# A change to a kernel

A Trainium2 kernel in Tile. Each change is traced through the code before it is run; then its result is given, and at the end why.

## The inputs

From the reference program:

~~~python
D_MODEL = 2048
BATCH = 1
SEQ = 512
DEPTH = 1
HEAD_DIM = 128
A_Q_HEADS = 8
A_KV_HEADS = 2
A_GROUP = A_Q_HEADS // A_KV_HEADS
WINDOW = 128
A_BLOCK = 128
B_HEADS = 8
GRID_W = 64
WIN_H = 8
WIN_W = 16
Q_COL_BLOCK = 16
K_COL_SPAN = Q_COL_BLOCK + WIN_W
D_FF = 5632
CONV_W = 3
ROPE_THETA = 10000.0
EPS = 1e-6
NEG = -1e30
A_Q_DIM = A_Q_HEADS * HEAD_DIM
A_KV_DIM = A_KV_HEADS * HEAD_DIM
B_DIM = B_HEADS * HEAD_DIM
IN_SPLITS = [A_Q_DIM, A_KV_DIM, A_KV_DIM, B_DIM, B_DIM, B_DIM, D_MODEL, D_MODEL]
IN_COLS = sum(IN_SPLITS)
kernel_name = "hybrid_window_gqa_natten_convglu"
_drawn_inputs = setup_inputs
def setup_inputs(seed: int = 0) -> dict:
    key = jax.random.key(seed)
    ks = jax.random.split(key, 20)
    f32 = jnp.float32
    def nrm(k, shape, scale):
        return jax.random.normal(k, shape, f32) * scale
    L = DEPTH
    return {
        "x": jax.random.normal(ks[0], (BATCH, SEQ, D_MODEL), f32),
        "norm_mix": 1.0 + nrm(ks[1], (L, D_MODEL), 0.02),
        "w_in": nrm(ks[2], (L, D_MODEL, IN_COLS), D_MODEL ** -0.5),
        "a_q_norm": 1.0 + nrm(ks[3], (L, HEAD_DIM), 0.02),
        "a_k_norm": 1.0 + nrm(ks[4], (L, HEAD_DIM), 0.02),
        "a_sink": nrm(ks[5], (L, A_Q_HEADS), 0.5),
        "b_q_norm": 1.0 + nrm(ks[6], (L, HEAD_DIM), 0.02),
        "b_k_norm": 1.0 + nrm(ks[7], (L, HEAD_DIM), 0.02),
        "b_rpb": nrm(ks[8], (L, B_HEADS, 2 * WIN_H - 1, 2 * WIN_W - 1), 0.1),
        "w_branch_a": nrm(ks[9], (L, A_Q_DIM, D_MODEL), A_Q_DIM ** -0.5),
        "w_branch_b": nrm(ks[10], (L, B_DIM, D_MODEL), B_DIM ** -0.5),
        "w_out": nrm(ks[11], (L, D_MODEL, D_MODEL), D_MODEL ** -0.5),
        "norm_ffn": 1.0 + nrm(ks[12], (L, D_MODEL), 0.02),
        "w_up": nrm(ks[13], (L, D_MODEL, 2 * D_FF), D_MODEL ** -0.5),
        "conv_w": nrm(ks[14], (L, CONV_W, 2 * D_FF), CONV_W ** -0.5),
        "conv_b": nrm(ks[15], (L, 2 * D_FF), 0.01),
        "w_down": nrm(ks[16], (L, D_FF, D_MODEL), D_FF ** -0.5),
    }
def setup_inputs(seed=0):
    import zlib
    import numpy as np
    out = dict(_drawn_inputs(seed))
    spreads = {}
    factors = {'norm_mix': 8.0,
     'a_q_norm': 8.0,
     'a_k_norm': 8.0,
     'a_sink': 8.0,
     'b_q_norm': 8.0,
     'b_k_norm': 8.0,
     'b_rpb': 6.726,
     'norm_ffn': 3.904,
     'conv_b': 7.769}
    for name, (base, spread) in spreads.items():
        noise = np.random.default_rng([zlib.crc32(name.encode()), seed]).standard_normal(out[name].shape)
        drawn = base * np.exp(spread * noise) if base else spread * noise
        out[name] = __import__('jax').numpy.asarray(drawn.astype(out[name].dtype))
    for name, factor in factors.items():
        out[name] = (out[name] * factor).astype(out[name].dtype)
    return out
~~~

## The kernel

This version passes the check below. Parts that the changes do not touch are left out, as marked.

~~~python
import math
from collections import deque
from contextlib import ExitStack
from functools import partial
import concourse.bass as bass
import concourse.tile as tile
from concourse import mybir
from concourse.masks import make_identity
from concourse._compat import with_exitstack
F32 = mybir.dt.float32
F32R = mybir.dt.float32r
AF = mybir.ActivationFunctionType
ALU = mybir.AluOpType
AX = mybir.AxisListType
PSUM = bass.MemoryType.PSUM
P = 128
D = 2048
S = 512
NT = S // P
KD = D // P
D_FF = 5632
HD = 128
EPS = 1e-6
ISQ = 1.0 / math.sqrt(HD)
KEPT = (("gffn", 16), ("conv_w", 264), ("conv_b", 88))
SMALLS = (("gqb", 1), ("gkb", 1), ("sink", 8), ("gqa", 128), ("gka", 128),
          ("cos", 256), ("sin", 256), ("mask_a", 384), ("mask_b", 112))
N_SLOTS, N_P, N_TR, AHEAD = 56, 8, 4, 400
FILL, EDGE = 124, 120
ATTENTION_RATE, RATE = 1.25, 3
READY = (2, 4, 6, 9, 12, 15, 16, 16)
C_QA, C_KVA, C_QB, C_KB, C_VB, C_GA, C_GB = 0, 1024, 1536, 2560, 3584, 4608, 6656
@with_exitstack
def trunk_kernel(
    ctx: ExitStack,
    tc: tile.TileContext,
    x_t, w_in, w_branch_a, w_branch_b, w_out, w_up, w_down,
    norm_mix, small_in, bias_b,
    out,
):
    nc = tc.nc
    pool = lambda name, bufs, **kw: ctx.enter_context(tc.tile_pool(name=name, bufs=bufs, **kw))
    const = pool("const", 1)
    small = pool("small", 4)
    fill = pool("fill", 1)
    big = pool("big", 1)
    pool("edge", 1, side="right").tile([P, EDGE], F32, tag="edge", name="edge")
    wst_ctx, att_ctx, f_ctx = ExitStack(), ExitStack(), ExitStack()
    wst = {"p": wst_ctx.enter_context(tc.tile_pool(name="wst", bufs=3, reuse_waits="tile"))}
    attp = lambda name, bufs, **kw: att_ctx.enter_context(tc.tile_pool(name=name, bufs=bufs, **kw))
    att = attp("att", 1, side="right")
    tmp = {"p": attp("tmp", 1, side="right"), "n": 4}
    banks = {
        "mm": attp("pmm", 4, space=PSUM),
        "tr": attp("ptr", N_TR, space=PSUM),
    }
    def slot(dt=F32):
        return big.tile([P, S], dt, tag="s", name="s", bufs=N_SLOTS)
    def scratch():
        return tmp["p"].tile([P, S], F32, tag="t", name="t", bufs=tmp["n"])
    def bank(tag):
        return banks[tag].tile([P, S], F32, tag=tag, name=tag)
    def dma(dst, src):
        tc.keep_in_program_order(nc.sync.dma_start(dst, src))
    def mm(o, l, r, start, stop):
        nc.tensor.matmul(o, l, r, start=start, stop=stop, skip_group_check=True)
    gmix = const.tile([P, KD], F32, tag="gmix", name="gmix")
    dma(gmix, norm_mix)
    warm = const.tile([P, 1], F32, tag="warm", name="warm")
    nc.vector.memset(warm, 0.0)
    nc.scalar.activation(warm, warm, AF.Square)
    ident = const.tile([P, P], F32, tag="ident", name="ident")
    make_identity(nc, ident)
    mhalf = const.tile([P, 16], F32, tag="mhalf", name="mhalf")
    nc.gpsimd.memset(mhalf, -0.5)
    ones = const.tile([P, P], F32, tag="ones", name="ones")
    nc.gpsimd.memset(ones, 1.0)
    nsink = const.tile([P, 8], F32, tag="nsink", name="nsink")
    n_kept = sum(width for _, width in KEPT)
    smalls = const.tile([P, n_kept], F32, tag="smalls", name="smalls")
    fill.tile([P, FILL], F32, tag="fill", name="fill")
    masks = att.tile([P, 1280], F32, tag="masks", name="masks")
    part = {}
    for held, names in ((smalls, KEPT), (masks, SMALLS)):
        at = 0
# ... lines 86 to 93 left out
    def load_smalls():
        dma(smalls, small_in[:, :n_kept])
        dma(masks[:, :small_in.shape[1] - n_kept], small_in[:, n_kept:])
        nc.vector.tensor_scalar(nsink, sink_s, -1.0, None, op0=ALU.mult)
    steps, units, queue = [], [], deque()
    at = {"load": 0, "sums": 0, "prep": 0, "use": 0}
    def step(layout, w, cols, acts, evac, k0=0, nk=KD, before=None, pre=None, post=None, rate=RATE):
        width = sum(n for _, n in cols)
        kpb = 1024 // width
        steps.append(partial(
            run_step, layout, kpb, width, nk, acts, evac, before, pre, post, rate))
        for k in range(0, nk, kpb):
            units.append(Plain(w, k0 + k, kpb, cols))
    class Plain:
        def __init__(self, w, k, kpb, cols):
            self.w, self.k, self.kpb, self.cols = w, k, kpb, cols
        def load(self, pieces=1):
            kpb = self.kpb
            self.raw = wst["p"].tile([P, 1024], F32, tag="raw", name="raw", bufs=3)
            view, c0 = self.raw.rearrange("p (a n) -> p a n", a=kpb), 0
            for c, n in self.cols:
                for a in range(0, kpb, kpb // pieces):
                    b = a + kpb // pieces
                    dma(
                        view[:, a:b, c0:c0 + n],
                        self.w[(self.k + a) * P:(self.k + b) * P, c:c + n].rearrange(
                            "(a p) n -> p a n", p=P))
                c0 += n
        def prep(self, *between, pieces=1):
            self.load(pieces)
            for work in between:
                work()
            hi = wst["p"].tile([P, 1024], F32R, tag="hi", name="hi", bufs=2)
            lo = wst["p"].tile([P, 1024], F32R, tag="lo", name="lo", bufs=2)
            n = 1024 // pieces
            for c in range(0, 1024, n):
                nc.scalar.copy(hi[:, c:c + n], self.raw[:, c:c + n])
                nc.vector.tensor_tensor(
                    lo[:, c:c + n], self.raw[:, c:c + n], hi[:, c:c + n].bitcast(F32),
                    ALU.subtract)
            self.hi = hi.rearrange("p (a n) -> p a n", a=self.kpb)
            self.lo = lo.rearrange("p (a n) -> p a n", a=self.kpb)
    def prep_to(n, between=(), **kw):
        for u in units[at["prep"]:n + 1]:
            if isinstance(u, Product) and u.first > ffn.get("limit", -1):
                break
            u.prep(*between, **kw)
            between = ()
            at["prep"] += 1
        for work in between:
            work()
    def advance(*between):
        prep_to(at["use"] + 1, between)
        for phase, d in (("sums", 2), ("load", 4)):
            while at[phase] < len(products_) and products_[at[phase]].ready(phase, at["use"] + d):
                getattr(products_[at[phase]], phase)()
                at[phase] += 1
        make_early()
    def next_unit():
        u = units[at["use"]]
        at["use"] += 1
        return u
    def run_queued(n):
        with tc.high_priority(offset=AHEAD):
            for _ in range(min(n, len(queue))):
                queue.popleft()()
    def run_step(layout, kpb, width, nk, acts, evac, before, pre, post, rate):
        if pre:
            pre()
        outs = width // P if layout == "f" else NT
        ps = [bank("mm") for _ in range(outs)]
        for kb in range(nk // kpb):
            if before:
                before(kb)
            u = next_unit()
            hi, lo = u.hi, u.lo
            advance()
            run_queued(int((kb + 1) * rate) - int(kb * rate))
            for o in range(outs):
                for a in range(kpb):
                    k = kb * kpb + a
                    ah, al = acts[k]
                    c = slice(o * P, (o + 1) * P)
                    if layout == "f":
                        lh, ll, rh, rl = hi[:, a, c], lo[:, a, c], ah, al
                    else:
                        lh, ll, rh, rl = ah[:, c], al[:, c], hi[:, a], lo[:, a]
                    dst = ps[o] if layout == "f" else ps[o][:, :width]
                    mm(dst, lh, rh, k == 0, False)
                    mm(dst, lh, rl, False, False)
                    mm(dst, ll, rh, False, k == nk - 1)
        for o in range(outs):
# ... lines 186 to 188 left out
    last = {}
    def split(src, alloc=slot, g=None):
        hi, lo = alloc(F32R), alloc(F32R)
        if g is None:
            nc.scalar.copy(hi, src)
            nc.vector.tensor_tensor(lo, src, hi.bitcast(F32), ALU.subtract)
        else:
            last["act"] = nc.scalar.activation(hi, src, AF.Copy, scale=g).ins
            last["dve"] = nc.vector.scalar_tensor_tensor(
                lo, src, g, hi.bitcast(F32), op0=ALU.mult, op1=ALU.subtract).ins
        return hi, lo
    def rs_from(ss, n, count):
        nc.vector.tensor_scalar(ss, ss, 1.0 / count, EPS, op0=ALU.mult, op1=ALU.add)
        nc.gpsimd.tensor_tensor(ss, ss, mhalf[:, :n], ALU.pow)
    def square_sum(name, k, src):
        if k == 0:
            sq = sums[name] = tmp["p"].tile([P, S], F32, tag="sq", name="sq", bufs=1)
            nc.scalar.activation(sq, src, AF.Square)
        else:
            one = scratch()
            nc.scalar.activation(one, src, AF.Square)
            nc.vector.tensor_tensor(sums[name], sums[name], one, ALU.add)
    def row_factor(name):
        sq, b = sums[name], bank("tr" if "tr" in banks else "mm")
        for t in range(NT):
            nc.tensor.matmul(b[:, t:t + 1], sq[:, t * P:(t + 1) * P], ones[:, :1],
                             start=True, stop=True)
        rs = const.tile([P, NT], F32, tag="rs" + name, name="rs")
        nc.vector.tensor_scalar(rs, b[:, :NT], 1.0 / D, EPS, op0=ALU.mult, op1=ALU.add)
        nc.gpsimd.tensor_tensor(rs, rs, mhalf[:, :NT], ALU.pow)
        for t in range(NT):
            dg = scratch()[:, :P]
            nc.vector.tensor_scalar(dg, ident, rs[:, t:t + 1], None, op0=ALU.mult)
            nc.tensor.matmul(b[:, t * P:(t + 1) * P], ones, dg, start=True, stop=True)
        row = const.tile([P, S], F32, tag="row", name="row")
        nc.scalar.copy(row, b)
        return rs, row
    hT, h2T, rows, sums = [], [], {}, {}
    xt, squared = [], []
    def load_xT(n):
        for k in range(len(xt), len(xt) + n):
            xt.append(slot())
            dma(xt[k], x_t[k * P:(k + 1) * P])
    def first_loads():
        load_xT(1)
        hT.append(split(xt[0], g=gmix[:, :1]))
        prep_to(0, pieces=2)
        load_xT(1)
        prep_to(1)
        load_xT(4)
    def split_hT(kb):
        done = len(hT)
        for k in range(done, READY[kb]):
            hT.append(split(xt[k], g=gmix[:, k:k + 1]))
        load_xT(min(READY[min(kb + 3, 7)] , KD) - len(xt))
        if kb == 5:
            load_smalls()
        with tc.issue_after(last["act"]), tc.issue_after(last["dve"]):
            for k in range(len(squared), done):
                squared.append(square_sum("m", k, xt[k]))
        if kb == 7:
            rows["rs"], rows["m"] = row_factor("m")
    def head_square(ps, nh, t, sums):
        raw = att.tile([P, 4, HD], F32, tag="qr", name="qr", bufs=5)
        nc.scalar.activation(raw[:, :nh], ps[:, :nh * HD].rearrange("p (h d) -> p h d", d=HD),
                             AF.Copy, scale=rows["rs"][:, t:t + 1])
        sq = scratch().rearrange("p (h d) -> p h d", d=HD)
        nc.scalar.activation(sq[:, :nh], raw[:, :nh], AF.Square)
        rs = sums[:, t, :nh]
        nc.vector.tensor_reduce(rs, sq[:, :nh], AX.X, ALU.add)
        rs_from(rs, nh, HD)
        return raw
    def head_norm(raw, nh, t, sums):
        nc.vector.tensor_tensor(
            raw[:, :nh], raw[:, :nh],
            sums[:, t, :nh].unsqueeze(2).to_broadcast([P, nh, HD]), ALU.mult)
    def rotary(raw, nh, g, t):
        nc.vector.tensor_tensor(
            raw[:, :nh], raw[:, :nh], g.unsqueeze(1).to_broadcast([P, nh, HD]), ALU.mult)
        r4 = raw.rearrange("p h (two f) -> p h two f", two=2)[:, :nh]
        a = scratch().rearrange("p (h two f) -> p h two f", two=2, f=HD // 2)[:, :nh]
        b = scratch().rearrange("p (h two f) -> p h two f", two=2, f=HD // 2)[:, :nh]
        cs = cos_s[:, t].unsqueeze(1).unsqueeze(1).to_broadcast([P, nh, 2, HD // 2])
        sn = sin_s[:, t].unsqueeze(1).unsqueeze(1).to_broadcast([P, nh, 2, HD // 2])
        nc.vector.tensor_tensor(a, r4, cs, ALU.mult)
        nc.vector.tensor_tensor(b, r4, sn, ALU.mult)
        nc.vector.tensor_tensor(r4[:, :, 0], a[:, :, 0], b[:, :, 1], ALU.subtract)
        nc.vector.tensor_tensor(r4[:, :, 1], a[:, :, 1], b[:, :, 0], ALU.add)
    def heads_T(tiles, h, g=None, grid=False):
        b = bank("tr")
        bv = b.rearrange("p (j r c) -> p r j c", j=4, r=8)
        for t in range(NT):
            o = bv[:, 2 * t:2 * t + 2] if grid else b[:, t * P:(t + 1) * P]
            nc.tensor.transpose(o, tiles[t][:, h], ident)
        return split(b, g=g)
    def row_heads(cols, nh, rotate, finish, on_evac=None, then=(), **kw):
        tiles, sums, res = [None] * NT, small.tile([P, NT, 4], F32, tag="rq", name="rq", bufs=3), [None] * nh
        def evac(t, ps):
            if on_evac:
                on_evac(t, ps)
            tiles[t] = head_square(ps, nh, t, sums)
        def rows_of(t):
            head_norm(tiles[t], nh, t, sums)
            if rotate is not None:
                rotary(tiles[t], nh, rotate, t)
        def head(h):
            res[h] = finish(tiles, h)
        def post():
            queue.extend(partial(rows_of, t) for t in range(NT))
            queue.extend(partial(head, h) for h in range(nh))
            queue.extend(then)
        step("t", w_in, cols, hT, evac, post=post, rate=ATTENTION_RATE, **kw)
        return res
    def split_rows(vh, vl, ps, rs):
        nc.scalar.activation(vh, ps, AF.Copy, scale=rs)
        nc.vector.scalar_tensor_tensor(
            vl, ps, rs, vh.bitcast(F32), op0=ALU.mult, op1=ALU.subtract)
    def v_b(pair):
        raws, res = [], [None] * 2
        def evac(m, ps):
            v = att.tile([P, S], F32, tag="v", name="v", bufs=4)
            nc.scalar.copy(
                v.rearrange("p (j r c) -> p j r c", j=4, r=8),
                ps.rearrange("p (r j c) -> p j r c", j=4, r=8))
            raws.append(v)
        def head(h):
            v = raws[h].rearrange("p (j r c) -> p j r c", j=4, r=8)
            nc.vector.tensor_tensor(
                v, v, rows["m"].rearrange("p (r j c) -> p j r c", j=4, r=8), ALU.mult)
            b = bank("tr")
            for j in range(4):
                nc.tensor.transpose(
                    b[:, j * P:(j + 1) * P], raws[h][:, j * P:(j + 1) * P], ident)
            res[h] = split(b)
        step("f", w_in, [(C_VB + pair * 256, 256)], hT, evac,
             post=lambda: queue.extend(partial(head, h) for h in range(2)),
             rate=ATTENTION_RATE)
        return res
    def kq_b(pair, v):
        def finish(tiles, h):
            return heads_T(tiles, h, gqb if h < 2 else gkb, grid=True)
        def run(i):
            behind(attention_b(pair * 2 + i, res[i], res[2 + i], v[i]))
        res = row_heads(
            [(C_QB + pair * 256, 256), (C_KB + pair * 256, 256)], 4, None, finish,
            then=[partial(run, 0), partial(run, 1)] + [behind] * (pair == 3))
    def kv_a(**kw):
        vh, vl = [], []
        def evac_v(t, ps):
            if t % 2 == 0:
                vh.append(slot(F32R))
                vl.append(slot(F32R))
            half = slice((t % 2) * 256, (t % 2) * 256 + 256)
            split_rows(vh[-1][:, half], vl[-1][:, half], ps[:, 256:], rows["rs"][:, t:t + 1])
        k = row_heads([(C_KVA, 512)], 2, gka, heads_T, on_evac=evac_v, **kw)
        return k, (vh, vl)
    def q_a(half, k, v):
        def run(i):
            behind(attention_a(half * 4 + i, res[i], k, v))
        res = row_heads([(C_QA + half * 512, 512)], 4, gqa, heads_T,
                        then=[partial(run, i) for i in range(4)])
    pending = []
    def behind(finish=None):
        if pending:
            pending.pop()()
        if finish:
            pending.append(finish)
    def attention(dst, q, k, v_at, add_bias, sink_h=None, grid=False):
        nm = small.tile([P, 4], F32, tag="nm", name="nm")
        sm = small.tile([P, 4], F32, tag="sm", name="sm")
        pr, spans = [], []
        for j in range(4):
# ... lines 361 to 368 left out
            s = att.tile([P, 384], F32, tag="p", name="p", bufs=N_P)
# ... lines 370 to 379 left out
        if sink_h is not None:
            es = small.tile([P, 4], F32, tag="es", name="es")
            nc.scalar.activation(es, nm, AF.Exp, bias=sink_s[:, sink_h:sink_h + 1])
            nc.vector.tensor_tensor(sm, sm, es, ALU.add)
        rc = small.tile([P, 4], F32, tag="rc", name="rc")
# ... lines 385 to 389 left out
    def attention_out(dst, pr, spans, v_at, grid):
        acc = bank("tr")
        for kt in range(4):
# ... lines 393 to 399 left out
            ph = att.tile([P, 384], F32R, tag="ph", name="ph", bufs=2)
            pl = att.tile([P, 384], F32R, tag="pl", name="pl", bufs=2)
# ... lines 402 to 408 left out
        res = att.tile([P, S], F32, tag="o", name="o", bufs=2)
# ... lines 410 to 416 left out
    def attention_b(h, q, k, v):
        bias = att.tile([P, 384], F32, tag="bias", name="bias", bufs=2)
        dma(bias, bias_b[:, h * 384:(h + 1) * 384])
        def add_bias(j, k0, n, ps, s):
            off = (k0 - j + 1) * P
            m0, nt = ((0, 2), (32, 3), (32, 3), (80, 2))[j]
            nc.vector.scalar_tensor_tensor(
                s, ps, ISQ, bias[:, off:off + n], op0=ALU.mult, op1=ALU.add)
            s4 = s.rearrange("p (i r c) -> p i r c", i=nt, c=16)
            msk = mb[:, m0:m0 + nt * 16].rearrange("p (i c) -> p i c", c=16)
            nc.vector.tensor_tensor(
                s4, s4, msk.unsqueeze(2).to_broadcast([P, nt, 8, 16]), ALU.add)
        return attention(
            out_b[h], q, k,
            lambda kt: (v[0][:, kt * P:(kt + 1) * P], v[1][:, kt * P:(kt + 1) * P]),
            add_bias, grid=True)
    def attention_a(h, q, k, v):
        g = h // 4
        def add_bias(j, k0, n, ps, s):
            off = (k0 - j + 1) * P
            nc.vector.scalar_tensor_tensor(
                s, ps, ISQ, ma[:, off:off + n], op0=ALU.mult, op1=ALU.add)
        def v_at(kt):
            c = (kt % 2) * 256 + g * P
            return v[0][kt // 2][:, c:c + P], v[1][kt // 2][:, c:c + P]
        return attention(out_a[h], q, k[g], v_at, add_bias, sink_h=h)
    dram = pool("dram", 1, space=bass.MemoryType.DRAM)
    out_a = [dram.tile([P, S], F32, name=f"out_a{h}") for h in range(8)]
    out_b = [dram.tile([P, S], F32, name=f"out_b{h}") for h in range(8)]
    ka, va = kv_a(before=split_hT, pre=first_loads)
    q_a(0, ka, va)
    v = v_b(0)
    q_a(1, ka, va)
    for pair in range(4):
        kq_b(pair, v)
        if pair < 3:
            v = v_b(pair + 1)
    ffn, products_, early, made = {}, [], deque(), deque()
    keep = tc.keep_in_program_order
    class Product:
        def __init__(self, w, first, kept, turn):
            self.w, self.first, self.turn = w, first, turn
            self.kept = dram.tile([P, 4, 256], F32, name=f"sums{first}") if kept else None
            self.made = False
        def ready(self, phase, n):
            return "f" in ffn and not early and self.first <= n
        def load(self):
            f = self.f = ffn["f"].tile([P, 7, 256], F32, tag="f", name="f", bufs=4)
            dma(f[:, 0:2], self.w[:, :, 0])
            dma(f[:, 2], self.w[:, 1, 1])
            if self.made:
                dma(f[:, 3:], self.kept)
            else:
                dma(f[:, 6], self.w[:, 0, 1])
        def sums(self):
            if not self.made:
                f = self.f
                keep(nc.vector.tensor_tensor(
                    f[:, 3:5], f[:, 2::-2], f[:, 6].unsqueeze(1).to_broadcast([P, 2, 256]),
                    ALU.add))
                keep(nc.vector.tensor_tensor(f[:, 5], f[:, 4], f[:, 2], ALU.add))
                keep(nc.vector.tensor_tensor(f[:, 6], f[:, 5], f[:, 1], ALU.add))
        def store(self):
            nc.gpsimd.dma_start(self.kept, self.f[:, 3:])
            self.made = True
        def prep(self, *between):
            self.parts = []
            for b, (tag, n) in enumerate((("a", 4), ("b", 3))):
                if between:
                    between[b]()
                at = 28 if self.turn else 16
                hi, lo = (
                    ffn["w"].tile(
                        [P, n * 256 + 32], F32R, tag=f"{half}{tag}{self.first % 2}",
                        name="w" + half, bufs=1)[:, at:at + n * 256].rearrange(
                            "p (f n) -> p f n", f=n)
                    for half in "hl")
                f = self.f[:, 4 * b:4 * b + n]
                keep(nc.scalar.copy(hi, f))
                keep(nc.vector.tensor_tensor(lo, f, hi.bitcast(F32), ALU.subtract))
                self.parts += [(hi[:, i], lo[:, i]) for i in range(n)]
            for work in between[2:]:
                work()
    def make_early():
        if "f" not in ffn or not early:
            return
        made.append(0)
        if len(made) % 5 == 0:
            return
        n = len(made) - len(made) // 5 - 1
        for move, i in (("store", n - 2), ("sums", n - 1), ("load", n)):
            if 0 <= i < len(early):
                getattr(early[i], move)()
        if n - 2 == len(early) - 1:
            early.clear()
    def quad(tag):
        return ffn["q"].tile([P, 2, S], F32, tag=tag, name=tag, bufs=2)
    def forms(src):
        y = src.rearrange("p j (t n) -> p (j t) n", t=2)
        one, two = (scratch().rearrange("p (t n) -> p t n", t=2) for _ in range(2))
        t = one[:, 0], one[:, 1], two[:, 0], two[:, 1]
        nc.vector.tensor_tensor(
            one, y[:, 3::-3], y[:, 1].unsqueeze(1).to_broadcast([P, 2, 256]), ALU.subtract)
        nc.vector.tensor_tensor(t[2], t[0], y[:, 0], ALU.add)
        nc.vector.tensor_tensor(t[3], t[2], y[:, 2], ALU.subtract)
        res = []
        for v in (y[:, 0], y[:, 2], t[3], t[1], t[0], t[2], y[:, 3]):
            o = slot(F32R)
            nc.scalar.copy(o[:, :256], v)
            nc.vector.tensor_tensor(o[:, 256:], v, o[:, :256].bitcast(F32), ALU.subtract)
            res.append(o)
        return res
    def products(w, c, acts, evac, before=None, kept=()):
        def run():
            ps = []
            for i in range(8):
                if before:
                    before(i)
                u = next_unit()
                for f, (wh, wl) in enumerate(u.parts):
                    if i == 0:
                        ps.append(bank("mm"))
                    a = acts[i][f]
                    for m in range(2):
                        o, s = ps[f][:, m * 256:(m + 1) * 256], slice(m * P, (m + 1) * P)
                        mm(o, wh[:, s], a[:, :256], i == m == 0, False)
                        mm(o, wh[:, s], a[:, 256:], False, False)
                        mm(o, wl[:, s], a[:, :256], False, i == 7 and m == 1)
                advance(*(combine(ps, evac) if i == 7 else ()))
                run_queued(1)
        steps.append(run)
        v = w.rearrange("(d b p) (h n) -> d p b h n", b=2, p=P, h=2)
        for i in range(8):
            u = Product(v[i, :, :, :, c:c + 256], len(units), i in kept, i == 0)
            units.append(u)
            products_.append(u)
            if i in kept:
                early.append(u)
    def combine(ps, evac):
        q1, q2, q4, q5, q7, q6, q3 = [p.rearrange("p (m n) -> p m n", m=2) for p in ps]
        v = lambda: scratch().rearrange("p (m n) -> p m n", m=2)
        top, low, p1, v2 = quad("u"), quad("u"), v(), v()
        left, right = slice(0, 256), slice(256, 512)
        add = lambda *args: keep(nc.vector.tensor_tensor(*args))
        def one():
            keep(nc.scalar.copy(p1, q1))
            add(top[:, :, left], q2, p1, ALU.add)
            keep(nc.scalar.copy(low[:, :, left], q4))
            keep(nc.scalar.copy(low[:, :, right], q5))
        def two():
            add(v2, p1, q6, ALU.subtract)
            add(p1, v2, low[:, :, right], ALU.add)
            keep(nc.vector.scalar_tensor_tensor(
                v2, q7, -1.0, v2, op0=ALU.mult, op1=ALU.subtract))
            add(top[:, :, right], q3, p1, ALU.add)
        def three():
            both = low.rearrange("p m (t n) -> p m t n", t=2)
            add(both, v2.unsqueeze(2).to_broadcast([P, 2, 2, 256]), both, ALU.subtract)
            evac(top, low)
        return one, two, three
    def end_attention():
        run_queued(len(queue))
        behind()
        att_ctx.close()
        ffn["q"] = pool("q", 2, side="right")
        tmp["p"], tmp["n"] = pool("tmp2", 1, side="right"), 3
        ffn["f"] = f_ctx.enter_context(tc.tile_pool(name="f", bufs=4, side="right"))
        banks.clear()
        banks["mm"] = pool("pmm2", 8, space=PSUM)
    ra, sg, merged, oa, ob = {}, {}, [None] * KD, [], []
    def gates(c0, base, evac, **kw):
        step("f", w_in, [(c0 + base * P, 512)], hT, lambda m, ps: evac(base + m, ps), **kw)
    def branch(w, m0, acts, evac, **kw):
        step("f", w, [(m0 * P, 512)], acts, lambda m, ps: evac(m0 + m, ps), nk=8, **kw)
    def sigmoid(m, ps, s):
        nc.vector.tensor_tensor(s, ps, rows["m"], ALU.mult)
        nc.scalar.activation(s, s, AF.Sigmoid)
    half = {}
    def slot_of(tag):
        if tag is None:
            return slot()
        if tag not in half:
            half[tag] = quad(tag)
            return half[tag][:, 0]
        return half.pop(tag)[:, 1]
    def gate_first(store):
        def evac(m, ps):
            tag = ({2: "u", 3: "o"} if store is sg else {2: "a"}).get(m // 4)
            store[m] = slot_of(tag)
            sigmoid(m, ps, store[m])
        return evac
    def gate_after(m, ps):
        s = scratch()
        sigmoid(m, ps, s)
        nc.vector.tensor_tensor(ra[m], ra[m], s, ALU.mult)
    def evac_a(m, ps):
        if m < 12:
            nc.vector.tensor_tensor(ra[m], ps, ra[m], ALU.mult)
        else:
            ra[m] = slot()
            nc.scalar.copy(ra[m], ps)
    def evac_b(m, ps):
        s, r = sg[m], ra[m]
        nc.vector.tensor_tensor(s, ps, s, ALU.mult)
        nc.vector.tensor_tensor(r, r, s, ALU.add)
        merged[m] = split(r)
    def load_parts(src):
        hi, lo = slot(F32R), slot(F32R)
        dma(lo.bitcast(F32), src)
        return hi, lo
    def split_parts(hi, lo):
        raw = lo.bitcast(F32)
        nc.scalar.copy(hi, raw)
        nc.vector.tensor_tensor(lo, raw, hi.bitcast(F32), ALU.subtract)
    def split_out(dst, src):
        for o in src:
            dst.append(load_parts(o))
            split_parts(*dst[-1])
    for blk in range(2):
        gates(C_GA, blk * 4, gate_first(ra))
    def load_a():
        end_attention()
        oa.extend(load_parts(o) for o in out_a)
    def before_gate(kb):
        if kb >= 4:
            for parts in oa[2 * kb - 8:2 * kb - 6]:
                split_parts(*parts)
# ... lines 644 to 646 left out
    gates(C_GA, 12, gate_after)
    def before_b(kb):
        if kb >= 4:
            split_out(ob, out_b[2 * kb - 8:2 * kb - 6])
# ... lines 651 to 654 left out
    x2, h2, scaled = [None] * KD, {}, {}
    total = [dram.tile([P, 2, S], F32, name=f"total{j}") for j in range(KD // 2)]
    def scale_pair(j):
        scaled[j] = quad("a")
        for i in range(2):
            m = 2 * j + i
            nc.scalar.activation(scaled[j][:, i], x2[m], AF.Copy, scale=gffn[:, m:m + 1])
    def form_pair(j):
        if j not in scaled:
            scale_pair(j)
        h2[j] = forms(scaled.pop(j))
    def project_out(n):
        def pre():
            for m in range(4 * n, 4 * n + 4):
                x2[m] = slot()
                dma(x2[m], x_t[m * P:(m + 1) * P])
        def before(kb):
            if n == 1 and kb in (2, 5):
                form_pair(0 if kb == 2 else 1)
            if n == 2 and kb == 3:
                scale_pair(2)
                scale_pair(3)
            if n == 3 and kb in (2, 4, 6, 7):
                form_pair({2: 2, 4: 3, 6: 4, 7: 5}[kb])
            if n == 3 and kb == 7:
                wst_ctx.close()
                ffn["w"] = ctx.enter_context(tc.tile_pool(name="w", bufs=2, reuse_waits="tile"))
                ffn["limit"] = at["use"] + 1
        def evac(o, ps):
            m = 4 * n + o
            nc.vector.tensor_tensor(x2[m], ps, x2[m], ALU.add)
            nc.gpsimd.dma_start(total[m // 2][:, m % 2], x2[m])
            square_sum("f", m, x2[m])
        def post():
            if n == 3:
                ffn["limit"] = len(units)
                prep_to(at["use"] + 1)
                form_pair(6)
                form_pair(7)
        step("f", w_out, [(n * 512, 512)], merged, evac, pre=pre, before=before, post=post)
    for n in range(4):
        project_out(n)
    pairs_ff = D_FF // 256
    act = [dram.tile([P, 2, S], F32, name=f"act{j}") for j in range(pairs_ff)]
    def scale(u):
        keep(nc.vector.tensor_tensor(
            u, u, rows["f"].unsqueeze(1).to_broadcast([P, 2, S]), ALU.mult))
    class Conv:
        def __init__(self, u, idx):
            self.u, self.idx = u, idx
        def middle(self):
            u, self.o, first = self.u, quad("o"), quad("a")
            for m in range(2):
                i = self.idx + m
                keep(nc.scalar.activation(
                    self.o[:, m], u[:, m], AF.Identity, bias=cb[:, i:i + 1], scale=cw[:, i, 1:2]))
                keep(nc.scalar.activation(first[:, m], u[:, m], AF.Copy, scale=cw[:, i, 0:1]))
            nc.gpsimd.dma_start(self.o[:, :, 1:], first[:, :, :S - 1], accum_op=ALU.add)
        def last(self):
            third = quad("a")
            for m in range(2):
                keep(nc.scalar.activation(
                    third[:, m], self.u[:, m], AF.Copy, scale=cw[:, self.idx + m, 2:3]))
            nc.gpsimd.dma_start(self.o[:, :, :S - 1], third[:, :, 1:], accum_op=ALU.add)
    parts = [range(pairs_ff // 2), range(pairs_ff // 2, pairs_ff)]
    acts = [[], []]
    wait = lambda: None
    unfinished = deque([wait, wait])
    def up(s):
        def evac(gate, val):
            g, v = Conv(gate, 2 * s), Conv(val, 44 + 2 * s)
            def silu():
                keep(nc.scalar.activation(g.o, g.o, AF.Silu))
            def out_part():
                keep(nc.vector.tensor_tensor(v.o, g.o, v.o, ALU.mult))
                nc.gpsimd.dma_start(act[s], v.o)
            before, after = unfinished.popleft(), unfinished.popleft()
            queue.extend((
                wait, lambda: (before(), scale(gate)), after, lambda: (g.middle(), g.last()),
                partial(scale, val), v.middle, wait, v.last))
            unfinished.extend((silu, out_part))
        def before(i):
            if s == 0 and i == 5:
                rows["f"] = row_factor("f")[1]
            if s == pairs_ff - 1 and i >= 1:
                load_act(0, i - 1)
                split_act(0, i - 2)
            if s == pairs_ff - 1 and i == 6:
                f_ctx.close()
                wst["p"] = ctx.enter_context(
                    tc.tile_pool(name="wst2", bufs=3, side="right", reuse_waits="tile"))
        products(w_up, s * 256, h2, evac, before=before,
                 kept=range(8) if s in (0, pairs_ff - 1) else (2, 3, 7))
    def load_act(part, n):
        for i in range(2 * (0 <= n < len(parts[part]))):
            acts[part].append(load_parts(act[parts[part][n]][:, i]))
    def split_act(part, n):
        for hi, lo in acts[part][2 * max(n, 0):2 * n + 2]:
            raw = lo.bitcast(F32)
            keep(nc.scalar.copy(hi, raw))
            keep(nc.vector.tensor_tensor(lo, raw, hi.bitcast(F32), ALU.subtract))
    def down(part, n):
        held = []
        def before(kb):
            if part == n == 0:
                load_act(0, kb + 7)
                split_act(0, kb + 6)
                if kb == 9:
                    queue.extend(unfinished)
            if part == 0 and n == 3:
                load_act(1, kb)
                split_act(1, kb - 1)
            if part == 1 and n == 0 and kb == 0:
                split_act(1, len(parts[0]) - 1)
            if kb == 8:
                for j in range(2):
                    held.append(quad("u"))
                    dma(held[j], total[2 * n + j])
        def evac(o, ps):
            m, x = 4 * n + o, held[o // 2]
            nc.vector.tensor_tensor(x[:, o % 2], ps, x[:, o % 2], ALU.add)
            if part == 0:
                if o % 2:
                    nc.gpsimd.dma_start(total[m // 2], x)
            else:
                nc.scalar.dma_start(out[m * P:(m + 1) * P], x[:, o % 2])
        step("f", w_down, [(n * 512, 512)], acts[part], evac, k0=2 * parts[part][0],
             nk=2 * len(parts[part]), before=before, rate=1)
    for s in range(pairs_ff):
        up(s)
    for part in range(2):
        for n in range(4):
            down(part, n)
    for st in steps:
        st()
def kernel(**inputs):
    import numpy as np
# ... lines 792 to 794 left out
    f = np.float32
    cols = lambda v: np.ascontiguousarray(v.reshape(-1, P).T)
    rep = lambda v: np.ascontiguousarray(np.broadcast_to(v.reshape(1, -1), (P, v.size)))
    half = HD // 2
    inv = (10000.0 ** (-np.arange(half) * (2.0 / HD))).astype(f)
    ang = (np.arange(S, dtype=f)[:, None] * inv[None, :]).astype(np.float64)
    tab = lambda v: np.ascontiguousarray(
        v.astype(f).reshape(NT, P, half).transpose(1, 0, 2))
    qi, ki = np.arange(P)[:, None], np.arange(384)[None, :] - P
    mask_a = np.where(np.abs(qi - ki) <= 128, 0.0, -1e30).astype(f)
    def col_mask(j, t0, t1):
        qc = 16 * j + np.arange(P)[:, None] % 16
        kc = 16 * t0 + np.arange(16 * (t1 - t0))[None, :]
        cs = np.clip(qc - 8, 0, 48)
        return np.where((kc >= cs) & (kc < cs + 16), 0.0, -1e30)
    mask_b = np.concatenate(
        [col_mask(0, 0, 2), col_mask(1, 0, 3), col_mask(3, 2, 4)], axis=1).astype(f)
    rq, cq = np.arange(P) // 16, np.arange(P) % 16
    dr = np.arange(8)[None, None, :, None] - rq[:, None, None, None] + 7
    dc = np.clip(16 * (np.arange(3)[None, :, None, None] - 1)
                 + np.arange(16)[None, None, None, :] - cq[:, None, None, None] + 15, 0, 30)
    bias_b = a["b_rpb"][0][:, dr, dc].transpose(1, 0, 2, 3, 4).reshape(P, 8 * 384)
    smalls = {
# ... lines 818 to 837 left out
    args = [nc.dram_tensor(n, v.shape, mybir.dt.from_np(v.dtype), kind="ExternalInput").ap()
            for n, v in arrays.items()]
    args.append(nc.dram_tensor("out_x", (D, S), F32, kind="ExternalOutput").ap())
# ... lines 841 to 845 left out
~~~

## The check

Each version is built for the chip and then run in the instruction-level simulator with its race detector on. The run must end, and the outputs must be finite and agree with the reference within bounds. A version can fail by a data race, a semaphore race, a deadlock, NaN or inf, wrong values, a read of memory that it has not written, or a refusal by the build. The simulator fills memory that was never written with NaN and refuses most reads of bytes that still belong to an earlier tile. Tile gives a tile its slot at its first write; tiles of one tag take their slots in the order in which the code first writes them, while other ready work may be reordered; a deadlock over slots is found when the kernel is built.

## Change 1, to the kernel above

~~~diff
--- before.py
+++ after.py
@@ -45,7 +45,7 @@
     fill = pool("fill", 1)
     big = pool("big", 1)
     pool("edge", 1, side="right").tile([P, EDGE], F32, tag="edge", name="edge")
-    wst_ctx, att_ctx, f_ctx = ExitStack(), ExitStack(), ExitStack()
+    wst_ctx, att_ctx = ExitStack(), ExitStack()
     wst = {"p": wst_ctx.enter_context(tc.tile_pool(name="wst", bufs=3, reuse_waits="tile"))}
     attp = lambda name, bufs, **kw: att_ctx.enter_context(tc.tile_pool(name=name, bufs=bufs, **kw))
     att = attp("att", 1, side="right")
@@ -148,7 +148,6 @@
             while at[phase] < len(products_) and products_[at[phase]].ready(phase, at["use"] + d):
                 getattr(products_[at[phase]], phase)()
                 at[phase] += 1
-        make_early()
     def next_unit():
         u = units[at["use"]]
         at["use"] += 1
@@ -451,34 +450,27 @@
         kq_b(pair, v)
         if pair < 3:
             v = v_b(pair + 1)
-    ffn, products_, early, made = {}, [], deque(), deque()
+    ffn, products_ = {}, []
     keep = tc.keep_in_program_order
     class Product:
-        def __init__(self, w, first, kept, turn):
-            self.w, self.first, self.turn = w, first, turn
-            self.kept = dram.tile([P, 4, 256], F32, name=f"sums{first}") if kept else None
-            self.made = False
+        def __init__(self, w, first, adder, turn):
+            self.w, self.first, self.adder, self.turn = w, first, adder, turn
         def ready(self, phase, n):
-            return "f" in ffn and not early and self.first <= n
+            return "f" in ffn and self.first <= n
         def load(self):
             f = self.f = ffn["f"].tile([P, 7, 256], F32, tag="f", name="f", bufs=4)
             dma(f[:, 0:2], self.w[:, :, 0])
             dma(f[:, 2], self.w[:, 1, 1])
-            if self.made:
-                dma(f[:, 3:], self.kept)
+            dma(f[:, 6], self.w[:, 0, 1])
+        def sums(self):
+            f, add = self.f, lambda *args: keep(self.adder.tensor_tensor(*args, ALU.add))
+            if self.adder is nc.vector:
+                add(f[:, 3:5], f[:, 2::-2], f[:, 6].unsqueeze(1).to_broadcast([P, 2, 256]))
             else:
-                dma(f[:, 6], self.w[:, 0, 1])
-        def sums(self):
-            if not self.made:
-                f = self.f
-                keep(nc.vector.tensor_tensor(
-                    f[:, 3:5], f[:, 2::-2], f[:, 6].unsqueeze(1).to_broadcast([P, 2, 256]),
-                    ALU.add))
-                keep(nc.vector.tensor_tensor(f[:, 5], f[:, 4], f[:, 2], ALU.add))
-                keep(nc.vector.tensor_tensor(f[:, 6], f[:, 5], f[:, 1], ALU.add))
-        def store(self):
-            nc.gpsimd.dma_start(self.kept, self.f[:, 3:])
-            self.made = True
+                add(f[:, 3], f[:, 2], f[:, 6])
+                add(f[:, 4], f[:, 0], f[:, 6])
+            add(f[:, 5], f[:, 4], f[:, 2])
+            add(f[:, 6], f[:, 5], f[:, 1])
         def prep(self, *between):
             self.parts = []
             for b, (tag, n) in enumerate((("a", 4), ("b", 3))):
@@ -497,39 +489,31 @@
                 self.parts += [(hi[:, i], lo[:, i]) for i in range(n)]
             for work in between[2:]:
                 work()
-    def make_early():
-        if "f" not in ffn or not early:
-            return
-        made.append(0)
-        if len(made) % 5 == 0:
-            return
-        n = len(made) - len(made) // 5 - 1
-        for move, i in (("store", n - 2), ("sums", n - 1), ("load", n)):
-            if 0 <= i < len(early):
-                getattr(early[i], move)()
-        if n - 2 == len(early) - 1:
-            early.clear()
     def quad(tag):
         return ffn["q"].tile([P, 2, S], F32, tag=tag, name=tag, bufs=2)
-    def forms(src):
+    def form_sums(src):
         y = src.rearrange("p j (t n) -> p (j t) n", t=2)
         one, two = (scratch().rearrange("p (t n) -> p t n", t=2) for _ in range(2))
         t = one[:, 0], one[:, 1], two[:, 0], two[:, 1]
-        nc.vector.tensor_tensor(
-            one, y[:, 3::-3], y[:, 1].unsqueeze(1).to_broadcast([P, 2, 256]), ALU.subtract)
-        nc.vector.tensor_tensor(t[2], t[0], y[:, 0], ALU.add)
-        nc.vector.tensor_tensor(t[3], t[2], y[:, 2], ALU.subtract)
+        keep(nc.vector.tensor_tensor(
+            one, y[:, 3::-3], y[:, 1].unsqueeze(1).to_broadcast([P, 2, 256]), ALU.subtract))
+        keep(nc.vector.tensor_tensor(t[2], t[0], y[:, 0], ALU.add))
+        keep(nc.vector.tensor_tensor(t[3], t[2], y[:, 2], ALU.subtract))
+        return y, one, two
+    def forms(src):
+        y, one, two = form_sums(src)
         res = []
-        for v in (y[:, 0], y[:, 2], t[3], t[1], t[0], t[2], y[:, 3]):
+        for v in (y[:, 0], y[:, 2], two[:, 1], one[:, 1], one[:, 0], two[:, 0], y[:, 3]):
             o = slot(F32R)
             nc.scalar.copy(o[:, :256], v)
             nc.vector.tensor_tensor(o[:, 256:], v, o[:, :256].bitcast(F32), ALU.subtract)
             res.append(o)
         return res
-    def products(w, c, acts, evac, before=None, kept=()):
+    def products(w, pairs, acts, evac, before=None, on_vector=()):
+        n = len(pairs)
         def run():
             ps = []
-            for i in range(8):
+            for i in range(n):
                 if before:
                     before(i)
                 u = next_unit()
@@ -541,17 +525,15 @@
                         o, s = ps[f][:, m * 256:(m + 1) * 256], slice(m * P, (m + 1) * P)
                         mm(o, wh[:, s], a[:, :256], i == m == 0, False)
                         mm(o, wh[:, s], a[:, 256:], False, False)
-                        mm(o, wl[:, s], a[:, :256], False, i == 7 and m == 1)
-                advance(*(combine(ps, evac) if i == 7 else ()))
+                        mm(o, wl[:, s], a[:, :256], False, i == n - 1 and m == 1)
+                advance(*(combine(ps, evac) if i == n - 1 else ()))
                 run_queued(1)
         steps.append(run)
-        v = w.rearrange("(d b p) (h n) -> d p b h n", b=2, p=P, h=2)
-        for i in range(8):
-            u = Product(v[i, :, :, :, c:c + 256], len(units), i in kept, i == 0)
+        for i in range(n):
+            u = Product(
+                w[pairs[i]], len(units), nc.vector if i in on_vector else nc.gpsimd, i == 0)
             units.append(u)
             products_.append(u)
-            if i in kept:
-                early.append(u)
     def combine(ps, evac):
         q1, q2, q4, q5, q7, q6, q3 = [p.rearrange("p (m n) -> p m n", m=2) for p in ps]
         v = lambda: scratch().rearrange("p (m n) -> p m n", m=2)
@@ -580,7 +562,7 @@
         att_ctx.close()
         ffn["q"] = pool("q", 2, side="right")
         tmp["p"], tmp["n"] = pool("tmp2", 1, side="right"), 3
-        ffn["f"] = f_ctx.enter_context(tc.tile_pool(name="f", bufs=4, side="right"))
+        ffn["f"] = pool("f", 4, side="right")
         banks.clear()
         banks["mm"] = pool("pmm2", 8, space=PSUM)
     ra, sg, merged, oa, ob = {}, {}, [None] * KD, [], []
@@ -695,7 +677,7 @@
     for n in range(4):
         project_out(n)
     pairs_ff = D_FF // 256
-    act = [dram.tile([P, 2, S], F32, name=f"act{j}") for j in range(pairs_ff)]
+    act = [dram.tile([P, 8, 256], F32, name=f"act{j}") for j in range(pairs_ff)]
     def scale(u):
         keep(nc.vector.tensor_tensor(
             u, u, rows["f"].unsqueeze(1).to_broadcast([P, 2, S]), ALU.mult))
@@ -709,80 +691,89 @@
                 keep(nc.scalar.activation(
                     self.o[:, m], u[:, m], AF.Identity, bias=cb[:, i:i + 1], scale=cw[:, i, 1:2]))
                 keep(nc.scalar.activation(first[:, m], u[:, m], AF.Copy, scale=cw[:, i, 0:1]))
-            nc.gpsimd.dma_start(self.o[:, :, 1:], first[:, :, :S - 1], accum_op=ALU.add)
+            keep(nc.gpsimd.dma_start(
+                self.o[:, :, 1:], first[:, :, :S - 1], accum_op=ALU.add))
         def last(self):
             third = quad("a")
             for m in range(2):
                 keep(nc.scalar.activation(
                     third[:, m], self.u[:, m], AF.Copy, scale=cw[:, self.idx + m, 2:3]))
-            nc.gpsimd.dma_start(self.o[:, :, :S - 1], third[:, :, 1:], accum_op=ALU.add)
-    parts = [range(pairs_ff // 2), range(pairs_ff // 2, pairs_ff)]
-    acts = [[], []]
+            keep(nc.gpsimd.dma_start(
+                self.o[:, :, :S - 1], third[:, :, 1:], accum_op=ALU.add))
+    parts = [range(7), range(7, 14), range(14, pairs_ff)]
+    acts = [[], [], []]
     wait = lambda: None
-    unfinished = deque([wait, wait])
+    unfinished = deque([wait, wait, wait])
+    def load_act(part, n):
+        if 0 <= n < len(parts[part]):
+            tiles = [slot(F32R) for _ in range(7)]
+            for o, i in zip(tiles, (0, 2, 7, 5, 4, 6, 3)):
+                dma(o[:, 256:].bitcast(F32), act[parts[part][n]][:, i])
+            acts[part].append(tiles)
+    def split_act(part, n):
+        if 0 <= n < len(parts[part]):
+            for o in acts[part][n]:
+                hi, lo = o[:, :256], o[:, 256:]
+                keep(nc.scalar.copy(hi, lo.bitcast(F32)))
+                keep(nc.vector.tensor_tensor(
+                    lo, lo.bitcast(F32), hi.bitcast(F32), ALU.subtract))
+    def next_part(part, n):
+        load_act(part, n)
+        split_act(part, n - 2)
     def up(s):
         def evac(gate, val):
             g, v = Conv(gate, 2 * s), Conv(val, 44 + 2 * s)
+            made = []
             def silu():
                 keep(nc.scalar.activation(g.o, g.o, AF.Silu))
             def out_part():
                 keep(nc.vector.tensor_tensor(v.o, g.o, v.o, ALU.mult))
-                nc.gpsimd.dma_start(act[s], v.o)
-            before, after = unfinished.popleft(), unfinished.popleft()
+                made.extend(form_sums(v.o))
+            def store():
+                y, one, two = made
+                dma(act[s][:, 0:4], y)
+                dma(act[s][:, 4:6], one)
+                dma(act[s][:, 6:8], two)
+            one, two, three = (unfinished.popleft() for _ in range(3))
             queue.extend((
-                wait, lambda: (before(), scale(gate)), after, lambda: (g.middle(), g.last()),
-                partial(scale, val), v.middle, wait, v.last))
-            unfinished.extend((silu, out_part))
+                wait, lambda: (one(), scale(gate)), two,
+                lambda: (three(), g.middle(), scale(val)), v.middle, wait, g.last, v.last))
+            unfinished.extend((silu, out_part, store))
         def before(i):
             if s == 0 and i == 5:
                 rows["f"] = row_factor("f")[1]
-            if s == pairs_ff - 1 and i >= 1:
-                load_act(0, i - 1)
-                split_act(0, i - 2)
-            if s == pairs_ff - 1 and i == 6:
-                f_ctx.close()
-                wst["p"] = ctx.enter_context(
-                    tc.tile_pool(name="wst2", bufs=3, side="right", reuse_waits="tile"))
-        products(w_up, s * 256, h2, evac, before=before,
-                 kept=range(8) if s in (0, pairs_ff - 1) else (2, 3, 7))
-    def load_act(part, n):
-        for i in range(2 * (0 <= n < len(parts[part]))):
-            acts[part].append(load_parts(act[parts[part][n]][:, i]))
-    def split_act(part, n):
-        for hi, lo in acts[part][2 * max(n, 0):2 * n + 2]:
-            raw = lo.bitcast(F32)
-            keep(nc.scalar.copy(hi, raw))
-            keep(nc.vector.tensor_tensor(lo, raw, hi.bitcast(F32), ALU.subtract))
+            if s == pairs_ff - 1:
+                next_part(0, i - 1)
+        view = w_up.rearrange("(d b p) (h n) -> d p b h n", b=2, p=P, h=2)
+        products(view[:, :, :, :, s * 256:(s + 1) * 256], range(KD // 2), h2, evac,
+                 before=before, on_vector=(0, 5) if s else ())
     def down(part, n):
         held = []
-        def before(kb):
-            if part == n == 0:
-                load_act(0, kb + 7)
-                split_act(0, kb + 6)
-                if kb == 9:
-                    queue.extend(unfinished)
-            if part == 0 and n == 3:
-                load_act(1, kb)
-                split_act(1, kb - 1)
-            if part == 1 and n == 0 and kb == 0:
-                split_act(1, len(parts[0]) - 1)
-            if kb == 8:
+        def before(i):
+            if n == 0:
+                next_part(part, 7 + i)
+            if part == 0 and n == 1 and i == 1:
+                queue.extend(unfinished)
+            if part < 2 and n == 3:
+                next_part(part + 1, i)
+            if part == 2 and i == 4:
                 for j in range(2):
-                    held.append(quad("u"))
+                    held.append(quad("ao"[j]))
                     dma(held[j], total[2 * n + j])
-        def evac(o, ps):
-            m, x = 4 * n + o, held[o // 2]
-            nc.vector.tensor_tensor(x[:, o % 2], ps, x[:, o % 2], ALU.add)
-            if part == 0:
-                if o % 2:
-                    nc.gpsimd.dma_start(total[m // 2], x)
-            else:
-                nc.scalar.dma_start(out[m * P:(m + 1) * P], x[:, o % 2])
-        step("f", w_down, [(n * 512, 512)], acts[part], evac, k0=2 * parts[part][0],
-             nk=2 * len(parts[part]), before=before, rate=1)
+        def evac(*results):
+            for j, r in enumerate(results):
+                if part < 2:
+                    keep(nc.gpsimd.dma_start(total[2 * n + j], r, accum_op=ALU.add))
+                else:
+                    keep(nc.vector.tensor_tensor(r, r, held[j], ALU.add))
+                    nc.scalar.dma_start(
+                        out.rearrange("(j m p) n -> j p m n", m=2, p=P)[2 * n + j], r)
+        view = w_down.rearrange("(d b p) (s h n) -> s d p b h n", b=2, p=P, s=4, h=2)
+        products(view[n], parts[part], acts[part], evac, before=before,
+                 on_vector=(0,) if n in (0, 3) else (0, 3))
     for s in range(pairs_ff):
         up(s)
-    for part in range(2):
+    for part in range(3):
         for n in range(4):
             down(part, n)
     for st in steps:
~~~

### Trace

**Step 1. The hunks in order.**
- `f_ctx` goes. Pool `f` (tag `f`, 4 bufs of [P,7,256]) now stays open to the end, and `wst2` is never opened.
- `make_early`, `kept`, `store`, `early` and `made` go. Every Product loads three quarters of its weights and forms the sums on Pool or on VectorE (`adder`).
- `forms` is split into `form_sums` (two scratch tiles, kept) and the copies.
- `products` takes `pairs`, so its length is `n = len(pairs)` instead of 8. `combine` runs at `i == n - 1`.
- `act` becomes [P,8,256] per pair in DRAM. `parts` has three ranges of 7, 7 and 8 pairs.
- `load_act` takes seven slots of tag `s` per pair, and `split_act` splits in place.
- `up`: `unfinished` holds three entries, and the queue items are rearranged.
- `down` now uses `products`, with `combine` and its `u` quads. It accumulates into `total` by DMA, and `held` uses tags `a` and `o`.

**Step 2. Layout of `act`.** `store` writes `y` at 0:4, `one` at 4:6 and `two` at 6:8. `load_act` reads `(0, 2, 7, 5, 4, 6, 3)`, which is y0, y2, two1, one1, one0, two0, y3. `forms` lists `y[:, 0], y[:, 2], two[:, 1], one[:, 1], one[:, 0], two[:, 0], y[:, 3]`. The two orders agree.

**Step 3. Are there enough `s` slots?** `h2` holds 8×7 = 56 slots, all of them. In up(21), `next_part(0, i - 1)` loads pair 0 at i=1, after the matmuls of unit 0 have been written, so the slots of `h2[0]` can be released. Pair 6 loads at i=7 into the slots of `h2[6]`. In down(0,3), i=0 uses the slots of `h2[7]`, and i=1 those of `acts[0][0]`, whose last reader was the unit before. For part 2, pair 7 loads in down(2,0) at i=0, into the slots of `acts[1][6]`. Splits trail loads by two: up(21) splits 0 to 4, and down(0,0) splits 5 at i=0 and 6 at i=1, each before its use. For part 2, pair 7 is split at i=2. This holds.

**Step 4. The f tiles.** After an advance with unit index `use`, units to `use+1` are prepared and units to `use+4` loaded, so three are live, against 4 bufs. At the last `w_out` unit (first product F), the limit lets only F be prepared, and F+1 to F+4 are live: four. Sums run to `use+2` before the next prep needs them. `f[:, 3]`, `f[:, 4]`, `f[:, 5]` and `f[:, 6]` are written in that order, and `f[:, 6]` is read by the first two before it is overwritten. The Pool operands are all SBUF fp32, which respects the Trainium skill's PSUM page, by which Pool cannot touch PSUM.

**Step 5. Are the activations stored before their loads?** Evac of s puts `silu`, `out_part` and `store` in `unfinished`, evac s+1 pops them, and they run in up(s+2) at i=0, 1, 2. For s=20 they run in down(0,0); for s=21 they are queued in down(0,1) at i=1. Part 0 (0 to 6) loads in up(21), part 1 in down(0,3), part 2 in down(1,3) and, its last pair, in down(2,0). All stores come earlier.

**Step 6. Tag `o`.** In up(s+1), `three()` (the store of the older `v.o`) precedes `g.middle` within one item, and `v.middle` comes in the next. Two bufs suffice in that order.

**Step 7. Tag `u` through an ordinary `up`.** Each `combine` asks for `top, low, p1, v2 = quad("u"), quad("u"), v(), v()`, and `u` has 2 bufs. So a new pair of `u` tiles needs the old gate and val released. Within a unit the order is matmuls, then `advance(*(combine(ps, evac) if i == n - 1 else ()))`, then `run_queued(1)`.

Evac s appends eight items at i=7. The `run_queued(1)` of that same unit pops the first (`wait`). In up(s+1):
- i=0: `one` and `scale(gate)`.
- i=1: `two`.
- i=2: `three`, `g.middle`, `scale(val)`.
- i=3: `v.middle`.
- i=4: `wait`.
- i=5: `g.last`.
- i=6: `v.last`.

The combine of up(s+1) is at i=7, after the last read of `val`. With eight units this closes exactly, with one unit to spare.

**Step 8. Does the same count hold for down(0,0)?** There `pairs` is `range(7)`, so n=7, i runs 0 to 6, and `combine` runs at i=6. The queue left by up(21) is again seven items, popped at i=0 to 6. `g.last` goes at i=5. At i=6 the order is:
1. `advance(one, two, three)`, that is, the new combine.
2. `run_queued(1)`, which pops `v.last` of s=21.

So the new combine is written before `v.last` in the program. Its `one` contains `keep(nc.scalar.copy(low[:, :, left], q4))`. The first write of `top` takes the slot of gate 21, whose last reader was `g.last` at i=5. `low` needs the other `u` slot, that of val 21.

**Step 9. When is val 21 released?** `v.last` reads it: `keep(nc.scalar.activation(third[:, m], self.u[:, m], AF.Copy, ...))`, with `self.u` = val. A tile is released only after all its accessors, so `low` cannot get the slot until this activation is done. Can the activation go ahead of the copy into `low`? `run_queued` uses `tc.high_priority(offset=AHEAD)`, which would let a free instruction move up. But both are passed through `keep = tc.keep_in_program_order`, both are on ScalarE, and the copy into `low` comes first in the code. So the copy into `low` waits for the slot, the slot waits for the activation of `v.last`, and the activation must follow the copy. That is a cycle with no way out.

**Step 10. Could the order be rescued by an extra pop or an earlier one?** Only `run_queued(1)` in `products` pops here; `queue.extend(unfinished)` comes later, in down(0,1). `prep_to` runs every `between` function whether or not a unit is prepared, so `combine` cannot slip past `advance`. The former code had no such clash, since `down` was an eleven-unit `step` that first asked for `u` at `kb == 8`, after the queue was empty.

**Step 11. Remaining places.** In down, `evac(top, low)` maps to pairs 2n and 2n+1, which matches the h halves of 256 columns in `(s h n)`. `total` accumulates on the kept Pool queue, and Tile orders the accesses to each tile. `held` takes one `a` and one `o` per n, from two bufs each. Scratch has 3 bufs; `form_sums` holds two until the store one unit later, with no combine between. The dropped `wst2` only frees space.

**Step 12. Weighing.** Layouts, `s` slots, `f` tiles and store-before-load hold. The one fault is certain on every schedule: in the seven-unit down(0,0), `low` wants the slot of val 21 while a later kept ScalarE read still owns it. The forecast is a deadlock over a slot of tag `u`, found when the kernel is built.

Verdict before the run: it deadlocks (chance of passing: 5 in 100).

### Result

The version deadlocked.

~~~text
DeadlockException: Deadlock detected!
Tile u_21239 (needed by I-21244, InstTensorCopy from kernel.py::546) is waiting for a slot of tag 'u' (without tag= or offset=, a tile's tag is its name) of pool 'q' (bufs=2); all of that tag's slots are held by u_20756, u_21238.
Tile f_21333 (needed by I-21334, InstDMACopy from kernel.py::64) is waiting for a slot of tag 'f' (without tag= or offset=, a tile's tag is its name) of pool 'f' (bufs=4); all of that tag's slots are held by f_21066, f_21130, f_21188, f_21265.
Tile mm_21294 (needed by I-21295, InstMatmult from kernel.py::66) is waiting for a slot of tag 'mm' (without tag= or offset=, a tile's tag is its name) of pool 'pmm2' (bufs=8); all of that tag's slots are held by mm_20812, mm_20819, mm_20826, mm_20833, mm_20840, mm_21273, mm_21280, mm_21287.
If the tiles on a line above must be live at the same time, raise bufs= for their tag or give some of them another tag.
  line 832, in kernel: with tile.TileContext(nc, schedule_with_timeline_sim=True) as tc:
~~~

## Trying a fix

Steps 8 and 9 found it: `u_21239` is `low` of down(0,0), blocked at the kept q4 copy I-21244; `u_21238` is the new `top` and `u_20756` val 21, awaiting `v.last`. The `f` and `mm` waits follow. A repair must write `v.last` before unit 6's combine.

~~~diff
--- before.py
+++ after.py
@@ -738,5 +738,5 @@
             queue.extend((
                 wait, lambda: (one(), scale(gate)), two,
-                lambda: (three(), g.middle(), scale(val)), v.middle, wait, g.last, v.last))
+                lambda: (three(), g.middle(), scale(val)), v.middle, g.last, v.last))
             unfinished.extend((silu, out_part, store))
         def before(i):
~~~

Seven items are queued; the first leaves in the unit of the combine, the other six at i=0 to 5. So `v.last` precedes the combine at i=6 of down(0,0), and val 21 can be released. `g.last` now follows `v.middle` by one unit; their `a` tiles still free in kept order, and Tile still orders the accumulations. No space is added. A second fault in the new accumulation into `total` remains the chief risk, a small one. Chance of passing: 86 in 100.

The patched version passed the check.

The run confirms that taking one `wait` from the queue clears the deadlock, and that no further fault fails this check; it was not run on a chip. The patch cures the order. It gives up the empty unit between `v.middle` and `g.last` in all `up` calls, though only `down(0, 0)` needed it. "A repair must write" is too strong: the message offers to "raise bufs= for their tag".

## Why change 1 failed

The rule comes from the code and the message: a `u` slot is free only after its old tile's last access, and here the kept ScalarE instructions stay in the order in which they are written. Where they do, a kept write must not precede, in the code, the kept read on the same engine that frees its slot. Before the change, the eight-unit `up` and the later first use of `u` in `down` kept that order.

On a chip. The build stops while the instructions are being ordered, so no program exists and nothing reaches a chip.

The trace in hindsight. Steps 8 and 9 decided it, and the message bears out the tag, the copy and the two held slots. That `high_priority` could not rescue the order rested on an unprinted property of the builder; the deadlock settles it.

Step 1 is false: "Every Product loads three quarters of its weights". `load` fetches blocks 0:2, 2 and 6, all four.

Step 7 is false: "with one unit to spare". `v.last` is popped at i = 6 and the combine is at i = 7, so no unit is spare; losing one is the fault. The patched version does have one to spare in `up`, since `v.last` goes at i = 5.

Step 11 is false: "The dropped `wst2` only frees space". Pool `f` now stays open: 4 × 7,168 = 28,672 bytes per partition, equal to `wst2`'s seven tiles of 4,096.

To carry over. When a loop that pops one queued item per trip is shortened, recount the pops before the next write to a tag that the queued work still reads. Check whether the last pop comes before or after that write, above all when both sides are kept in program order on one engine.
